# A change to a kernel

A Trainium2 kernel in raw Bass. Each change is traced through the code before it is run; then its result is given, and at the end why.

## The inputs

From the reference program:

~~~python
D_MODEL = 1024
BATCH = 1
SEQ = 128
DEPTH = 2
DEC_BATCH = 1
DEC_SEQ = 512
PAST_LEN = 128
GRID_W = 64
Q_BLOCK = 128
ROPE_THETA = 10000.0
DIFF_HEADS = 4
DIFF_HEAD_DIM = 64
DIFF_V_DIM = 2 * DIFF_HEAD_DIM
DIFF_QK_WIDTH = DIFF_HEADS * 2 * DIFF_HEAD_DIM
DIFF_WIDTH = DIFF_HEADS * DIFF_V_DIM
GQA_HEADS = 8
GQA_KV_HEADS = 2
GQA_HEAD_DIM = 64
GQA_GROUP = GQA_HEADS // GQA_KV_HEADS
GQA_WIDTH = GQA_HEADS * GQA_HEAD_DIM
GQA_KV_WIDTH = GQA_KV_HEADS * GQA_HEAD_DIM
FOURIER_GROUPS = 4
FOURIER_GROUP_DIM = 128
FOURIER_WIDTH = FOURIER_GROUPS * FOURIER_GROUP_DIM
N_BRANCH = 3
BRANCH_WIDTH = 512
IN_SIZES = (DIFF_QK_WIDTH, DIFF_QK_WIDTH, DIFF_WIDTH, GQA_WIDTH, GQA_KV_WIDTH, GQA_KV_WIDTH,
            FOURIER_WIDTH, N_BRANCH * D_MODEL)
IN_COLS = sum(IN_SIZES)
PEER_HEADS = 8
PEER_KEYS = 128
PEER_EXPERTS = PEER_KEYS * PEER_KEYS
PEER_QUERY_DIM = 128
PEER_HALF = PEER_QUERY_DIM // 2
PEER_TOPK = 16
PEER_CHUNK = 128
DEEPNORM_ALPHA = (2 * DEPTH) ** 0.25
def setup_inputs(seed: int = 0) -> dict:
    key = jax.random.key(seed)
    ks = jax.random.split(key, 24)
    def nrm(k, shape, scale):
        return jax.random.normal(k, shape, jnp.float32) * scale
    d = D_MODEL
    return {
        'x_prompt': nrm(ks[0], (BATCH, SEQ, d), 1.0),
        'x_sample': nrm(ks[1], (DEC_BATCH, DEC_SEQ, d), 1.0),
        'cache_diff_k': nrm(ks[2], (DEC_BATCH, DEPTH, PAST_LEN, DIFF_HEADS, 2 * DIFF_HEAD_DIM), 1.0),
        'cache_diff_v': nrm(ks[3], (DEC_BATCH, DEPTH, PAST_LEN, DIFF_HEADS, DIFF_V_DIM), 1.0),
        'cache_gqa_k': nrm(ks[4], (DEC_BATCH, DEPTH, PAST_LEN, GQA_KV_HEADS, GQA_HEAD_DIM), 1.0),
        'cache_gqa_v': nrm(ks[5], (DEC_BATCH, DEPTH, PAST_LEN, GQA_KV_HEADS, GQA_HEAD_DIM), 1.0),
        'c': nrm(ks[6], (DEC_BATCH, d), 1.0),
        'c_ctx': nrm(ks[7], (d,), 1.0),
        'w_mod': nrm(ks[8], (DEPTH, d, 6 * d), 0.5 * d ** -0.5),
        'b_mod': nrm(ks[9], (DEPTH, 6 * d), 0.01),
        'w_in': nrm(ks[10], (DEPTH, d, IN_COLS), d ** -0.5),
        'diff_lam': nrm(ks[11], (DEPTH, 4, DIFF_HEAD_DIM), 0.1),
        'diff_norm_g': 1.0 + nrm(ks[12], (DEPTH, DIFF_V_DIM), 0.01),
        'q_norm_g': 1.0 + nrm(ks[13], (DEPTH, GQA_HEAD_DIM), 0.01),
        'k_norm_g': 1.0 + nrm(ks[14], (DEPTH, GQA_HEAD_DIM), 0.01),
        'w_branch': nrm(ks[15], (DEPTH, N_BRANCH, BRANCH_WIDTH, d), DEEPNORM_BETA * BRANCH_WIDTH ** -0.5),
        'w_out': nrm(ks[16], (DEPTH, d, d), DEEPNORM_BETA * d ** -0.5),
        'ln_g': 1.0 + nrm(ks[17], (DEPTH, 2, d), 0.01),
        'ln_b': nrm(ks[18], (DEPTH, 2, d), 0.01),
        'peer_wq': nrm(ks[19], (DEPTH, d, PEER_HEADS * PEER_QUERY_DIM), d ** -0.5),
        'peer_subkeys': nrm(ks[20], (DEPTH, PEER_HEADS, 2, PEER_KEYS, PEER_HALF), PEER_HALF ** -0.5),
        'peer_u': nrm(ks[21], (DEPTH, PEER_EXPERTS, d), d ** -0.5),
        'peer_v': nrm(ks[22], (DEPTH, PEER_EXPERTS, d), DEEPNORM_BETA),
    }
def setup_inputs(seed=0):
    import zlib
    import numpy as np
    out = dict(_drawn_inputs(seed))
    spreads = {}
    factors = {'cache_diff_k': 7.599,
     'cache_diff_v': 7.265,
     'cache_gqa_k': 8.0,
     'cache_gqa_v': 8.0,
     'b_mod': 3.993,
     'diff_lam': 8.0,
     'diff_norm_g': 8.0,
     'q_norm_g': 8.0,
     'k_norm_g': 5.68}
    for name, (base, spread) in spreads.items():
        noise = np.random.default_rng([zlib.crc32(name.encode()), seed]).standard_normal(out[name].shape)
        drawn = base * np.exp(spread * noise) if base else spread * noise
        out[name] = __import__('jax').numpy.asarray(drawn.astype(out[name].dtype))
    for name, factor in factors.items():
        out[name] = (out[name] * factor).astype(out[name].dtype)
    return out
~~~

## The kernel

This version passes the check below. Parts that the changes do not touch are left out, as marked.

~~~python
from contextlib import ExitStack
from dataclasses import dataclass
import concourse.bass as bass
from concourse import mybir
from concourse.alu_op_type import AluOpType as ALU
F32 = mybir.dt.float32
F32R = mybir.dt.float32r
U32 = mybir.dt.uint32
BF16 = mybir.dt.bfloat16
ACT = mybir.ActivationFunctionType
AX = mybir.AxisListType
P = 128
D = 1024
KC = D // P
LAYERS = 2
NT = 5
T = NT * P
TILES = ((0, 1, 2), (3, 4))
FIRST = (0, 3)
COLS = (3 * P, 2 * P)
# ... lines 21 to 27 left out
RING = 4
SLOT = 2048
# ... lines 30 to 36 left out
MERGE_A, OUT_A = 37, 55
MERGE_B, WQA, MERGE_B2, OUT_B, SUB, WQB, PEER = 59, 62, 66, 81, 85, 86, 90
NB = KEYS // 2
PER_LAYER = PEER + 2 * NB
def merge_slot(group, n):
    if group == 0:
        return MERGE_A + n
    return MERGE_B + n if n < HALF else MERGE_B2 + n - HALF
def out_slot(group, k):
    return (OUT_A, OUT_B)[group] + k
POSITION = [n % RING for n in range(MERGE_A)] \
# ... lines 48 to 50 left out
FILLS = [POSITION.count(p) for p in range(RING + 1)]
# ... lines 52 to 64 left out
PAIR_STEPS = N_UNIT // 2
TILE_PAIRS = UNITS // 2
N_T = 3 * TILE_PAIRS + 6 * (PAIR_STEPS - TILE_PAIRS)
# ... lines 68 to 75 stand in the diff
NS = 2
ND = NT - NS
TD = ND * P
D0 = NS * P
# ... lines 80 to 89 left out
PHASES = 2 * NS
GB = 8
PER_TURN = 16
TURNS = P // PER_TURN
# ... lines 94 to 115 left out
def out_step(group, k):
    return (0, 4 * len(TILES[0]))[group] + len(TILES[group]) * k
# ... lines 118 to 124 stand in the diff
            return ctx.enter_context(nc.semaphore(name))
        slab_floats = 53200
# ... lines 127 to 139 left out
        sidx, _ = at("sidx", [NS, P], row_at, U32)
        sgate, _ = at("sgate", [NS, P], row_at + NS * P)
# ... lines 142 to 159 left out
        ring, o = at("ring", [RING, SLOT], o)
        ht_at = o
        hT, o = at("hT", [KC, T], o)
# ... lines 163 to 166 left out
        ring_lo, _ = at("ring_lo", [RING, SLOT], ring_at, F32R)
        hT_lo, _ = at("hT_lo", [KC, T], ht_at, F32R)
# ... lines 169 to 193 left out
        ring_4, _ = at("ring_4", [SLOT], ck_at + SLOT)
        ring_4_lo, _ = at("ring_4_lo", [SLOT], ck_at + SLOT, F32R)
        rot, _ = at("rot", [4, 1024], tmp_at)
        in_hi = [at("in_hi0", [SLOT], f_at, F32R)[0],
                 at("in_hi1", [SLOT], tmp_at + 4224, F32R)[0]]
# ... lines 199 to 203 left out
        mhi = [at("mhi0", [SLOT], z_at + 3 * D, F32R)[0], at("mhi1", [SLOT], ck_at, F32R)[0]]
        sg, t = at("sg", [2, T], tmp_at + 3840 + 2 * D)
        mtmp, t = at("mtmp", [T], t)
# ... lines 207 to 252 left out
        qT2_a, _ = at("qT2_a", [8, COLS[0]], k_at)
# ... lines 254 to 274 left out
        set_a = Picked(work_a, pairs_a, whole_a, cand16_a, sif16_a, sv_a, si_a, sif_a, idx_a, pv_a, pi_a, pif_a, pw_a, pm_a)
        set_c = Picked(work_a, pairs_a, whole_a, cand16_a, sif16_a, sv_a, si_a, sif_a, idx, pv_a, pi_a, pif_a, pw_a, pm_a)
        set_b = Picked(work, pairs, whole, cand16, sif16, sv, si, sif, idx, pv, pi, pif, pw, pm)
# ... lines 278 to 291 left out
        hT_hi, o = at("hT_hi", [KC, TD], q2_at, F32R)
# ... lines 293 to 298 left out
        ring_hi[1], o = at("ring_hi1", [SLOT], score_at, F32R)
# ... lines 300 to 324 left out
        slot_full = [sem(f"slot_full{i}") for i in range(RING + 1)]
# ... lines 326 to 374 left out
        h_hi_ready = sem("h_hi_ready")
        h_lo_ready = sem("h_lo_ready")
# ... lines 377 to 382 stand in the diff
        mT_hi_ready = sem("mT_hi_ready")
        mT_lo_ready = sem("mT_lo_ready")
        mg_full = sem("mg_full")
        sg_ready = sem("sg_ready")
        mg_done = sem("mg_done")
        out_full = sem("out_full")
# ... lines 389 to 408 left out
        hhi_ready = sem("hhi_ready")
# ... lines 410 to 430 left out
        def wait_slot(eng, l, n, extra=0):
            p = POSITION[n]
            eng.wait_ge(slot_full[p], 16 * (l * FILLS[p] + POSITION[:n].count(p) + 1 + extra))
# ... lines 434 to 438 left out
        for g in range(2):
            merges = []
            for n in range(6):
                done = 24 * g + 4 * n
                merges += [(mg_full, N_MG, done + 2), (mg_full, N_MG, done + 4), (mg_full, N_MG, done + 4)]
            outs = [(out_full, N_OUT, out_step(g, k + 1)) for k in range(4)]
            if g == 0:
                last_use += merges + outs
            else:
                last_use += merges[:HALF] + [(q_full, N_Q, 4 + k + 1) for k in range(4)] + merges[HALF:] + outs
# ... lines 449 to 461 left out
        def split_slot(group, g):
            return out_slot(group, g - 12) if g >= 12 else merge_slot(group, 3 * (g // 2) + 2 * (g % 2))
        def slot_at(n):
            return ring_4[:, :] if POSITION[n] == RING else ring[:, POSITION[n], :]
        def slot_lo_at(n):
            return ring_4_lo[:, :] if POSITION[n] == RING else ring_lo[:, POSITION[n], :]
        @block.sync
        def _(sp):
            def load(l, n):
# ... lines 471 to 478 stand in the diff
                    elif RING not in POSITION[:n] and POSITION[n] == RING:
                        sp.wait_ge(o_full, layer_at(l, N_UNIT, N_UNIT))
                    else:
# ... lines 482 to 493 stand in the diff
                                 ).then_inc(g_loaded[u], 16)
                sp.wait_ge(g_stored[0], layer_at(l, 16 * ND, 16 * ND))
                sp.wait_ge(g_early, 16 * (l + 1))
                load_g(0, 0)
                load_g(1, 1)
                sp.wait_ge(h_full, layer_at(l, 2 * NB, 2))
                sp.wait_ge(g_stored[1], layer_at(l, 16 * ND, 16 * ND))
                load(l, PEER + RING)
                with sp.Fori(0, NB // 2 - 2) as i:
                    for u in range(4):
                        b2 = u // 2
                        if u % 2 == 0:
                            sp.wait_ge(h_full, l * (2 * NB) + i * 4 + 2 * (b2 + 2))
                        else:
                            sp.wait_ge(v_full, l * NB + i * 2 + (b2 + 1))
                        sp.dma_start(ring[:, (RING + 1 + u) % RING, :],
                                     weights[bass.ds(l * PER_LAYER + i * 4 + (PEER + RING + 1 + u), 1)]
                                     .rearrange("o p f -> (o p) f")
                                     ).then_inc(slot_full[(RING + 1 + u) % RING], 16)
                        if u % 2 == 0:
                            sp.wait_ge(weighed, l * NB + i * 2 + (b2 + 1))
                            load_g(i * 2 + (2 + b2), b2)
                for s in range(2 * NB - 3, 2 * NB):
                    old = s - RING
                    if old % 2:
                        sp.wait_ge(h_full, layer_at(l, 2 * NB, 2 * ((old + 1) // 2 + 1)))
                    else:
                        sp.wait_ge(v_full, layer_at(l, NB, old // 2))
                    load(l, PEER + s)
                    if s < 2 * NB - 1:
                        b = s - (2 * NB - 3) + NB - 2
                        sp.wait_ge(weighed, layer_at(l, NB, b - 1))
                        load_g(b, b % 2)
            sp.wait_ge(layer_done, LAYERS)
            sp.dma_start(y.rearrange("t p d -> p t d"), x[:, :, :]).then_inc(y_stored, 16)
            sp.wait_ge(y_stored, 16)
        @block.gpsimd
        def _(pool):
# ... lines 532 to 534 left out
            for l in range(LAYERS):
# ... lines 536 to 542 left out
                pool.dma_start(one(x_wait).rearrange("o t p d -> p (o t) d"), x[:, :, :]).then_inc(x_away, 16)
                for k in range(N_IN):
                    p = POSITION[IN_SLOT[k]]
# ... lines 546 to 548 left out
                pool.wait_ge(blk_ready, layer_at(l, N_BLK, 2))
                pool.dma_start(one(new_gk).rearrange("o p n -> (o p) n"), zk[:, 0, :]).then_inc(kv_stored, 16)
                pool.wait_ge(z_ready, layer_at(l, N_Z, 5 * 9))
# ... lines 552 to 571 stand in the diff
                    if n == GB // 2:
                        pool.wait_ge(g_stored[1], layer_at(l, 16 * ND, 16 * ND))
                    if n >= GB:
# ... lines 575 to 580 left out
                for phase in range(PHASES):
                    if phase % 2 == 0:
                        pool.wait_ge(sidx_ready, layer_at(l, NS, phase // 2 + 1))
# ... lines 584 to 591 left out
        def _(pe):
# ... lines 593 to 599 left out
            with pe.Fori(0, LAYERS) as l:
                def three(out, a_hi, a_lo, b_hi, b_lo, first, final):
                    mm(out, a_hi, b_hi, start=first, stop=False)
                    mm(out, a_hi, b_lo, start=False, stop=False)
                    return mm(out, a_lo, b_hi, start=False, stop=final)
# ... lines 605 to 623 left out
                def ln_turn(part, src, tiles, first=0):
                    for t in tiles:
                        pe.wait_ge(xn_ready, layer_at(l, 10, 5 * part + t + 1))
                        for h in range(2):
# ... lines 628 to 633 left out
                            for c in range(4):
                                last = turn(bank(ln_bank(part, t, h), c * P, c * P + P),
                                            src[:, t - first, (4 * h + c) * P:(4 * h + c + 1) * P])
# ... lines 637 to 646 left out
                def project(k):
                    pe.wait_ge(in_lo_ready, layer_at(l, N_IN, k + 1))
                    w_hi = in_hi[k % 2][:, :].rearrange("p (k n) -> p k n", k=KC)
                    w_lo = ring_lo[:, POSITION[IN_SLOT[k]], :].rearrange("p (k n) -> p k n", k=KC)
# ... lines 651 to 816 left out
                def merge(group, j):
                    pos, half, dc = j // 8, j % 8 // 4, j % 4
                    n = BRANCHES[pos]
                    slot = merge_slot(group, 6 * pos + 3 * half + 1)
                    wb = slot_at(slot).rearrange("p (c n) -> p c n", c=4)
# ... lines 822 to 829 stand in the diff
                        pe.wait_ge(out_done, layer_at(l, N_OUT, out_step(0, 4) - 3 + j))
                    elif group and j < 6:
                        pe.wait_ge(mg_done, layer_at(l, N_MG, 24 + j - 3))
                    elif j >= 2:
                        pe.wait_ge(mg_done, layer_at(l, N_MG, 24 * group + j - 1))
# ... lines 835 to 842 left out
                    group_sum(y_part, wb[:, :, dc * P:dc * P + P], src).then_inc(mg_full, 1)
                def group_sum(out, a, b):
                    return group(out, [(a[:, c, :], b[:, c, :]) for c in range(4)])
                def project_out(grp):
                    pe.wait_ge(mg_done, layer_at(l, N_MG, 24 * grp + 23))
                    tiles = TILES[grp]
                    for k in range(4):
                        pe.wait_ge(olo_ready, layer_at(l, N_OLO, 4 * grp + k + 1))
                        w_hi = mhi[k % 2][:, :].rearrange("p (c n) -> p c n", c=KC)
                        w_lo = slot_lo_at(out_slot(grp, k)).rearrange("p (c n) -> p c n", c=KC)
                        for t in tiles:
                            i = t - tiles[0]
                            j = len(tiles) * k + i
                            if j >= 4:
                                pe.wait_ge(out_done, layer_at(l, N_OUT, out_step(grp, 0) + j - 3))
# ... lines 858 to 863 left out
                            last.then_inc(out_full, 1)
                def score_tile(t):
                    pe.wait_ge(qcur2_ready, l * len(TILES[1]) + t - TILES[1][0] + 1)
                    pe.wait_ge(score_ready, l * NT + t)
                    keys = ring[:, POSITION[SUB], 0:1024].rearrange("p (h n) -> p h n", h=HEADS)
# ... lines 869 to 874 left out
                def score_early(t):
                    if t:
                        pe.wait_ge(score_ready, layer_at(l, NT, t))
                    for h in range(HEADS):
                        for p in range(2):
                            r = slice(64 * p, 64 * p + 64)
                            last = mm(PS[:, 2048 + 1024 * p + h * P:2048 + 1024 * p + h * P + P],
                                      qT2_a[r, h, t * P:t * P + P], keys_a[r, h, :], start=True, stop=True)
                    last.then_inc(sc_full, 1)
                def queries(slot, j0, toks):
                    size = toks.stop - toks.start
                    for k in range(4):
# ... lines 887 to 891 left out
                        for n in range(2):
                            last = group(bank(b, c0 + n * size, c0 + n * size + size),
                                         [(w[:, c, n * P:n * P + P], hT[:, c, toks]) for c in range(KC)])
                        last.then_inc(q_full, 1)
                def tokens_first(t):
                    if t:
                        pe.wait_ge(htok_ready, layer_at(l, 2 * NS, 2 * t))
                    for h in range(2):
                        for c in range(4):
                            last = turn(bank(2 + h, c * P, c * P + P), hT[:, 4 * h + c, t * P:t * P + P])
# ... lines 902 to 912 left out
                for j in range(24):
                    merge(1, j)
                    if j == 3:
# ... lines 916 to 919 left out
                        pe.wait_ge(mg_done, layer_at(l, N_MG, 24 + 4))
# ... lines 921 to 1011 left out
        def _(act):
# ... lines 1013 to 1018 left out
            with act.Fori(0, LAYERS) as l:
# ... lines 1020 to 1042 left out
                def in_slot_hi(k):
                    if k < N_IN:
                        wait_slot(act, l, IN_SLOT[k])
                        nc.scalar.copy(in_hi[k % 2][:, :], ring[:, POSITION[IN_SLOT[k]], :]).then_inc(in_hi_ready, 1)
# ... lines 1047 to 1051 left out
                for t in range(NT):
# ... lines 1053 to 1058 left out
                    nc.scalar.copy(of_tile(h_hi, t), hT[:, :, t * P:t * P + P]).then_inc(h_hi_ready, 1)
                    if t == 2:
                        in_slot_hi(1)
                def project(k):
                    for t in range(NT):
# ... lines 1064 to 1069 left out
                        elif k == 2:
# ... lines 1071 to 1126 left out
                dft_out1(0)
                for k in range(1, 5):
                    dft_out1(k)
# ... lines 1130 to 1138 stand in the diff
                    act.wait_ge(mx_ready, layer_at(l, N_UNIT, g + 1))
                    s0 = 1536 * (g % 2)
                    for m in range(2):
# ... lines 1142 to 1144 left out
                def probs_out(g, m):
# ... lines 1146 to 1149 left out
                    for part in range(1 if t == 0 else 2):
# ... lines 1151 to 1153 left out
                        elif (part == 0) == fifth_first:
# ... lines 1155 to 1161 left out
                for d in range(0, N_UNIT, 2):
# ... lines 1163 to 1165 left out
                    if d == 8:
                        slot_hi(0, 0)
# ... lines 1168 to 1172 left out
                def merged_hi(group, c):
                    act.wait_ge(mg_done, layer_at(l, N_MG, 24 * group + 16 + c + 1))
# ... lines 1175 to 1179 left out
                def sigmoids(group, j):
                    act.wait_ge(mg_full, layer_at(l, N_MG, 24 * group + j + 1))
# ... lines 1182 to 1188 stand in the diff
                def restore(group):
                    for t in TILES[group]:
                        act.dma_start(x_mix[:, t, :], x_wait[bass.ds(l, 1), t].rearrange("o p d -> p (o d)")).then_inc(x_back[t], 16)
                    merged_hi(group, 7)
                    for g in (14, 15):
                        act.wait_ge(out_full, layer_at(l, N_OUT, out_step(group, g - 13)))
                        slot_hi(group, g)
                def queries_out(dst, j):
                    act.wait_ge(q_full, layer_at(l, N_Q, (j | 1 if j < 4 else j) + 1))
                    k = 2 * (j % 4)
                    size = dst.shape[2]
                    b, c0 = query_at(j, size)
                    nc.scalar.copy(dst[:, k:k + 2, :], bank(b, c0, c0 + 2 * size).rearrange("p (h n) -> p h n", h=2)
                                   ).then_inc(q_ready, 1)
                def expand_indices(t, b):
                    act.wait_ge(sif_ready, l * NT + t + 1)
                    nc.scalar.copy(b.sif16[:, :, :, :], b.sif[:, :, :].unsqueeze(3).broadcast_to([P, 16, TOPK, TOPK])
                                   ).then_inc(sif16_ready, 1)
                def exp_best(t, b):
                    act.wait_ge(best_ready, l * NT + t + 1)
                    A(b.pw[:, :, :], b.pv[:, :, :], ACT.Exp).then_inc(exp_ready, 1)
                slot_hi(0, 1)
                for j in range(24):
# ... lines 1212 to 1222 left out
                        rows_out(1)
                    sigmoids(0, j)
# ... lines 1225 to 1236 stand in the diff
                for j in range(24):
                    sigmoids(1, j)
                    if j == 1:
                        modulate(1, (0, 1))
                    if j == 3:
# ... lines 1242 to 1252 stand in the diff
                    if j in (8, 12):
                        t = (j - 8) // 4
                        for h in range(2):
                            act.wait_ge(htok_full, layer_at(l, 2 * NS, 2 * t + h + 1))
                            nc.scalar.copy(hT[:, 4 * h:4 * h + 4, t * P:t * P + P],
                                           bank(2 + h).rearrange("p (c n) -> p c n", c=4)).then_inc(htok_ready, 1)
                    if j == 13:
                        expand_indices(1, set_a)
                    if j == 16:
                        exp_best(1, set_a)
                restore(1)
                root(9, 4, 3)
# ... lines 1265 to 1270 stand in the diff
                def query_tile(t):
                    act.wait_ge(sc_full, l * NT + t)
# ... lines 1273 to 1275 left out
                def split_hi(s, n):
                    act.wait_ge(slot_full[s], 16 * (l * FILLS[s] + n + (POSITION[:PEER].count(s) + 1)))
                    nc.scalar.copy(ring_hi[s][:, :], ring[:, s, :]).then_inc(hi_ready, 1)
# ... lines 1279 to 1293 stand in the diff
                        def gate_quad(i, q):
                            act.wait_ge(oh_ready, l * N_QUAD + t * QUADS + i * 4 + (q + 1))
# ... lines 1296 to 1300 left out
                        def quad_out(i, u):
                            act.wait_ge(quad_full, l * N_QUAD + t * QUADS + i * 4 + (16 * half + u + 1))
                            nc.scalar.copy(st[:, :, bass.ds(i * 16 + 4 * u, 4)],
                                           bank(4 + u).rearrange("p (t j) -> p j t", t=4)).then_inc(quad_ready, 1)
                        if half == 0:
                            gate_quad(0, 0)
                            gate_quad(0, 1)
                        with act.Fori(0, 4 - half) as i:
                            for u in range(4):
                                gate_quad(i, 16 * half + u + 2)
                                quad_out(i, u)
                        if half:
# ... lines 1313 to 1316 left out
                        act.wait_ge(quad_ready, l * N_QUAD + t * QUADS + 16 * (half + 1))
                        parts = ((0, EARLY), (EARLY, NB)) if final and half == 1 else ((0, NB),)
                        for b0, b1 in parts:
                            act.dma_start(
                                gate_matrix.rearrange("b p (g n) -> p b g n", g=2 * ND)[:, b0:b1, bass.ds(t * 2 + half, 1), :]
                                .rearrange("p b g n -> p b (g n)"),
# ... lines 1323 to 1328 stand in the diff
                    expand_tile(t)
                expand_tile(ND - 1, final=True)
# ... lines 1331 to 1342 left out
                def picked_gelu(s):
                    act.wait_ge(picked_ready, layer_at(l, NS, s + 1))
                    A(weight[:, :], picked[:, :], ACT.Gelu).then_inc(picked_act, 1)
                def block_of(i, u):
                    b = i * 2 + u
                    gelu(b)
                    split_hi((3 + 2 * u) % RING, i + (3 + 2 * u) // RING)
                    weight_hi(b, u)
                    split_hi((4 + 2 * u) % RING, i + (4 + 2 * u) // RING)
                act.wait_ge(g_stored[0], layer_at(l, 16 * ND, 16 * ND))
                split_hi(2, 0)
                gelu(0, False)
                split_hi(3, 0)
                weight_hi(0, 0)
                split_hi(0, 1)
                block_of(0, 1)
                for phase in range(PHASES):
                    first, final = phase * TURNS, phase * TURNS + TURNS
                    with act.Fori(max(first, 1), min(final, NB // 2 - 1)) as i:
# ... lines 1362 to 1366 left out
                split_hi(3, NB // 2 - 1)
# ... lines 1368 to 1372 left out
        def _(dve):
# ... lines 1374 to 1385 left out
            with dve.Fori(0, LAYERS) as l:
# ... lines 1387 to 1405 left out
                def h_low(t):
                    ts = slice(t * P, t * P + P)
                    dve.wait_ge(h_hi_ready, layer_at(l, NT, t + 1))
                    tt(hT_lo[:, :, ts], hT[:, :, ts], of_tile(h_hi, t).bitcast(F32), ALU.subtract).then_inc(h_lo_ready, 1)
# ... lines 1410 to 1440 left out
                for t in range(NT):
                    dve.wait_ge(xT_full, layer_at(l, N_XT, 2 * t + 2))
                    for c in range(4):
                        k = 4 + c
                        s = 0 if t == 0 else 1
                        last = ts_(hT[:, k, t * P:t * P + P], bank(4 + (2 * t + 1) % 4, c * P, c * P + P),
# ... lines 1447 to 1498 left out
                mod_add(5)
                dve.wait_ge(kv_stored, 64 * (l + 1))
# ... lines 1501 to 1507 stand in the diff
                    dve.wait_ge(s_full, layer_at(l, N_UNIT, g + 1))
                    s0 = 1536 * (g % 2)
# ... lines 1510 to 1564 left out
                def gated(group, j):
                    size = COLS[group]
                    dve.wait_ge(sg_ready, layer_at(l, N_MG, 24 * group + j + 1))
# ... lines 1568 to 1581 left out
                def mixed_in(group, j):
# ... lines 1583 to 1588 left out
                    dve.wait_ge(out_full, layer_at(l, N_OUT, out_step(group, 0) + j + 1))
# ... lines 1590 to 1600 left out
                def renormed(t, k):
                    inverse_root(k, [t])
                    post_norm(x_mix, lnr, [t])
                    dve.drain()
                    for h in range(2):
                        nc.vector.bn_stats(stats[:, t, h, :], x[:, t, 512 * h:512 * h + 512])
# ... lines 1607 to 1744 left out
                def listed(t):
                    chosen(t, set_a, sgate[:, t, :])
# ... lines 1747 to 1750 left out
                def pick(t, gates, expanded):
                    best_eight(t, set_b, late)
                    dve.wait_ge(tile_expanded, expanded)
                    found_eight(set_b, late, 0)
                    found_eight(set_b, late, 1)
                    next_eight(set_b)
                    found_next(set_b)
                    pair_sums(set_b)
                    pairs_found(set_b)
                    pairs_next(set_b)
                    places(set_b)
                    looked_up(t, set_b)
                    return chosen(t, set_b, gates)
                def hidden(n):
                    t, b = n // 11, set_a
                    step = n % 11
                    if step == 0:
                        best_eight(t, b, early)
                    if step in (1, 2):
                        found_eight(b, early, step - 1)
                    if step == 3:
                        next_eight(b)
                    if step == 4:
                        found_next(b)
                    if step == 5:
                        pair_sums(b)
                    if step == 6:
                        pairs_found(b)
                    if step == 7:
                        pairs_next(b)
                    if step == 8:
                        places(b)
                    if step == 9:
                        looked_up(t, b)
                    if step == 10:
                        listed(t)
# ... lines 1787 to 1797 stand in the diff
                        hidden(16)
                    if j == 14:
                        hidden(17)
                        hidden(18)
                    if 15 <= j < 21:
                        hidden(j + 4)
                merged_lo(1, 6)
# ... lines 1805 to 1811 stand in the diff
                for t in TILES[1]:
                    normalise(t, xn2[:, t - FIRST[1], :]).then_inc(xn_ready, 1)
                for n in range(25, 32):
                    hidden(n)
                chosen(2, set_c, idx[:, 2, :]).then_inc(idx_ready, 1)
# ... lines 1817 to 1833 left out
                with dve.Fori(1, ND) as t:
                    pick(t + NS, idx[:, 2, :], l * ND + t + 1).then_inc(idx_ready, 1)
                    expand(t)
                dve.wait_ge(hhi_ready, l + 1)
                tt(hT_lo[:, :, D0:T], hT[:, :, D0:T], hT_hi[:, :, :].bitcast(F32), ALU.subtract).then_inc(hlo_ready, 1)
# ... lines 1839 to 1841 left out
                sums = [acc[:, 0, :].rearrange("p (c n) -> p c n", c=KC), acc[:, 1, :].rearrange("p (c n) -> p c n", c=KC),
                        spare[:, :].rearrange("p (c n) -> p c n", c=KC), hT[:, :, 0:P]]
# ... lines 1844 to 1853 left out
                def rows_of(phase, turn, c):
# ... lines 1855 to 1859 left out
                    if phase % 2 == 0:
                        hs = hT[:, :, s * P:s * P + P]
# ... lines 1862 to 1865 left out
                def two_blocks(phase, i, final=False):
                    if phase % 2:
                        copy(weight16[:, :], weight[:, bass.ds((i - phase * TURNS) * PER_TURN, PER_TURN)])
                    for u in range(2):
# ... lines 1870 to 1876 left out
                        if not (final and u == 1):
# ... lines 1878 to 1881 left out
                        if not (final and u == 1):
# ... lines 1883 to 1903 left out
                for phase in range(PHASES):
                    first, final = phase * TURNS, phase * TURNS + TURNS
# ... lines 1906 to 1909 left out
                    if phase % 2 == 0:
                        copy(pick16[:, :], pick16[:, :]).then_inc(picked_ready, 1)
                        dve.wait_ge(picked_act, layer_at(l, NS, phase // 2 + 1))
# ... lines 1913 to 1927 left out
                for t in range(ND):
                    stt(x[:, NS + t, :], x[:, NS + t, :], ALPHA, mixed[:, t, :], ALU.mult, ALU.add)
                dve.drain()
                for t in range(NS, NT):
# ... lines 1932 to 1939 left out
def constants(np):
# ... lines 1941 to 1961 left out
    dft = [(g(ang) / np.sqrt(f(4 * P))).astype(np.float32).reshape(4, P, 4 * P).transpose(1, 0, 2).reshape(P, SLOT)
           for g in (np.cos, np.sin)]
    return table, dft
def weight_stream(np, w_mod, w_in, w_branch, w_out, peer_wq, peer_subkeys, peer_u, peer_v, dft):
    out = np.zeros((LAYERS, PER_LAYER, P, SLOT), np.float32)
    def columns(w, c0, width=256):
        return w[:, c0:c0 + width].reshape(-1, P, width).transpose(1, 0, 2).reshape(P, -1)
    for l in range(LAYERS):
# ... lines 1970 to 1976 left out
        for group in range(2):
            for pos, n in enumerate((2, 0, 1)):
                for half in range(2):
                    m = 6 * pos + 3 * half
# ... lines 1981 to 1983 left out
                    s[merge_slot(group, m + 1)] = columns(branch, 512 * half, 512)
                    for g in range(2):
                        s[merge_slot(group, m + 2 * g)] = columns(w_in[l], 2816 + n * D + 512 * half + 256 * g)
            for k in range(4):
                s[out_slot(group, k)] = columns(w_out[l], 256 * k)
        for k in range(4):
            s[WQA + k] = s[WQB + k] = columns(peer_wq[l], 256 * k)
        s[SUB, :, 0:1024] = peer_subkeys[l].transpose(1, 3, 0, 2).reshape(P, 1024)
        u = peer_u[l].reshape(P, NB, 2, KC, P).transpose(1, 4, 3, 2, 0).reshape(NB, P, SLOT)
        v = peer_v[l].reshape(P, NB, 2, D).transpose(1, 0, 2, 3).reshape(NB, P, SLOT)
# ... lines 1994 to 1997 left out
    return out.reshape(LAYERS * PER_LAYER, P, SLOT)
def build(nc):
    def dram(name, shape, kind):
        return nc.dram_tensor(name, shape, F32, kind=kind).ap()
    ins = {n: dram(n, s, "ExternalInput") for n, s in (
        ("weights", (LAYERS * PER_LAYER, P, SLOT)), ("u_rows", (LAYERS * EXPERTS, D)),
# ... lines 2004 to 2006 left out
    outs = {n: dram(n, s, "ExternalOutput") for n, s in (
        ("y", (NT, P, D)), ("new_dk", (LAYERS, P, 512)), ("new_dv", (LAYERS, P, 512)),
# ... lines 2009 to 2015 stand in the diff
    rows = np.concatenate([i["diff_lam"].reshape(LAYERS, 256), i["q_norm_g"], i["k_norm_g"], i["diff_norm_g"]], 1)
    b = i["b_mod"]
# ... lines 2018 to 2033 left out
def kernel(**inputs):
# ... lines 2035 to 2042 left out
    return (y[0:1], y[1:].reshape(1, 512, D),
            r["new_dk"].reshape(1, LAYERS, P, 4, P), r["new_dv"].reshape(1, LAYERS, P, 4, P),
            r["new_gk"].reshape(1, LAYERS, P, 2, 64), r["new_gv"].reshape(1, LAYERS, P, 2, 64))
~~~

## The check

Each version is built for the chip and then run in the instruction-level simulator with its race detector on. The run must end, and the outputs must be finite and agree with the reference within bounds. A version can fail by a data race, a semaphore race, a deadlock, NaN or inf, wrong values, a read of memory that it has not written, or a refusal by the build. The simulator fills memory that was never written with NaN and refuses most reads of bytes that still belong to an earlier tile.

## Change 1, to the kernel above

~~~diff
--- before.py
+++ after.py
@@ -68,8 +68,8 @@
 N_BR = NT
 N_MG = 48
 N_OUT = 20
-N_MHI = 32
-N_MLO = 24
+N_SPLITS = 12
+N_MHI = 20
 N_OLO = 8
 N_MT = 2 * KC
 N_Q = 12
@@ -118,7 +118,7 @@
 def layer_at(l, per_layer, n):
     return l * per_layer + n
 def trunk(nc, weights, u_rows, v_rows, consts, x_in, cond, bcol, rows, lnrows, cache_k, cache_v, x_wait,
-          y, new_dk, new_dv, new_gk, new_gv, gate_matrix):
+          y, new_dk, new_dv, new_gk, new_gv, gate_matrix, gate_splits):
     ctx = ExitStack()
     with ctx:
         def sem(name):
@@ -377,6 +377,9 @@
         in_hi_ready = sem("in_hi_ready")
         in_lo_ready = sem("in_lo_ready")
         mhi_ready = sem("mhi_ready")
+        mhi_full = [sem(f"mhi_full{i}") for i in range(2)]
+        hi_stored = sem("hi_stored")
+        lo_stored = sem("lo_stored")
         mlo_ready = sem("mlo_ready")
         olo_ready = sem("olo_ready")
         keys_full = sem("keys_full")
@@ -471,8 +474,25 @@
                 sp.dma_start(slot_at(n),
                              weights[bass.ds(l * PER_LAYER + n, 1)].rearrange("o p f -> (o p) f")
                              ).then_inc(slot_full[POSITION[n]], 16)
+            def store_lo(l, g):
+                sp.wait_ge(mlo_ready, layer_at(l, N_SPLITS, g + 1))
+                sp.dma_start(gate_splits[2 * g + 1], slot_lo_at(split_slot(0, g)).bitcast(F32)).then_inc(lo_stored, 16)
+            def load_hi(l, g):
+                if g < 2:
+                    sp.wait_ge(out_full, layer_at(l, N_OUT, out_step(0, g + 3)))
+                else:
+                    sp.wait_ge(mg_full, layer_at(l, N_MG, 24 + 2 * (g - 1)))
+                sp.wait_ge(hi_stored, layer_at(l, 16 * N_SPLITS, 16 * N_SPLITS))
+                sp.dma_start(mhi[g % 2][:, :].bitcast(F32), gate_splits[2 * g]).then_inc(mhi_full[g % 2], 16)
+            def load_lo(l, g):
+                n = split_slot(1, g)
+                sp.wait_ge(lo_stored, layer_at(l, 16 * N_SPLITS, 16 * N_SPLITS))
+                sp.dma_start(slot_lo_at(n).bitcast(F32), gate_splits[2 * g + 1]).then_inc(slot_full[POSITION[n]], 16)
+            split_of = [{split_slot(group, g): g for g in range(N_SPLITS)} for group in range(2)]
             with sp.Fori(0, LAYERS) as l:
                 for n in range(PEER + RING):
+                    if n - 4 in split_of[0]:
+                        store_lo(l, split_of[0][n - 4])
                     if n < RING:
                         if n in (0, RING - 1):
                             sp.wait_ge(ring_free, l * 2 + (1 if n == 0 else 2))
@@ -482,12 +502,28 @@
                         before = max(k for k in range(n) if POSITION[k] == POSITION[n])
                         s, per, value = last_use[before]
                         sp.wait_ge(s, layer_at(l, per, value))
+                        if before in split_of[0]:
+                            sp.wait_ge(lo_stored, layer_at(l, 16 * N_SPLITS, 16 * (split_of[0][before] + 1)))
                     if n == WQA:
                         sp.wait_ge(out_full, layer_at(l, N_OUT, out_step(0, 4)))
                         sp.dma_start(keys_a[:, :, :].rearrange("p h n -> p (h n)"),
                                      weights[bass.ds(l * PER_LAYER + SUB, 1), :, 0:HEADS * P].rearrange("o p f -> (o p) f")
                                      ).then_inc(keys_full, 16)
-                    load(l, n)
+                    for half in range(6):
+                        if n == merge_slot(1, 3 * half + 1):
+                            if half:
+                                load_hi(l, 2 * half)
+                        if n == merge_slot(1, 3 * half + 2):
+                            if half == 0:
+                                load_hi(l, 0)
+                            else:
+                                load_hi(l, 2 * half + 1)
+                    if n == WQA:
+                        load_hi(l, 1)
+                    if n in split_of[1]:
+                        load_lo(l, split_of[1][n])
+                    else:
+                        load(l, n)
                 def load_g(b, u):
                     sp.dma_start(G[:, u, :, :, :].rearrange("p g j t -> p (g j t)"),
                                  gate_matrix[bass.ds(b, 1)].rearrange("o p n -> (o p) n")
@@ -552,20 +588,18 @@
                 pool.dma_start(one(new_dk).rearrange("o p n -> (o p) n"), z[:, 0, 0, :]).then_inc(kv_stored, 16)
                 pool.dma_start(one(new_dv).rearrange("o p n -> (o p) n"), V[:, 0, 0:512]).then_inc(kv_stored, 16)
                 pool.dma_start(one(new_gv).rearrange("o p n -> (o p) n"), V[:, 0, 512:640]).then_inc(kv_stored, 16)
-                def slot_lo(group, g):
-                    n = split_slot(group, g)
-                    pool.wait_ge(mhi_ready, layer_at(l, N_MHI, 16 * group + g + 1))
+                def slot_lo(g):
+                    n = split_slot(0, g)
+                    pool.wait_ge(mhi_ready, layer_at(l, N_MHI, g + 1))
                     nc.gpsimd.tensor_tensor(slot_lo_at(n), slot_at(n), mhi[g % 2][:, :].bitcast(F32),
                                             ALU.subtract).then_inc(mlo_ready, 1)
                 for g in range(10):
-                    slot_lo(0, g)
+                    slot_lo(g)
                 pool.wait_ge(row_full, layer_at(l, 2, 2))
                 pool.dma_start(lnr[:, :, :], lnrows[l * 2:l * 2 + 1].rearrange("o a n -> (o a n)")
                                .partition_broadcast(P)).then_inc(ln1_rows, 16)
                 for g in range(10, 12):
-                    slot_lo(0, g)
-                for g in range(12):
-                    slot_lo(1, g)
+                    slot_lo(g)
                 pool.wait_ge(g_stored[0], layer_at(l, 16 * ND, 16 * ND))
                 def gather(phase, k):
                     n = phase * P + k
@@ -822,8 +856,11 @@
                     g = j // 2
                     size = COLS[group]
                     ts = slice(FIRST[group] * P, FIRST[group] * P + size)
-                    if j % 2 == 0:
-                        pe.wait_ge(mlo_ready, layer_at(l, N_MLO, 12 * group + g + 1))
+                    if j % 2 == 0 and group == 0:
+                        pe.wait_ge(mlo_ready, layer_at(l, N_SPLITS, g + 1))
+                    elif j % 2 == 0:
+                        wait_slot(pe, l, split_slot(1, g))
+                        pe.wait_ge(mhi_full[g % 2], layer_at(l, 8 * N_SPLITS, 16 * (g // 2 + 1)))
                     wg_hi = mhi[g % 2][:, :].rearrange("p (c n) -> p c n", c=KC)
                     wg_lo = slot_lo_at(split_slot(group, g)).rearrange("p (c n) -> p c n", c=KC)
                     if group and j < 4:
@@ -1130,9 +1167,14 @@
                     dft_out2(k - 1)
                 dft_out2(4)
                 def slot_hi(group, g):
-                    n = split_slot(group, g)
+                    n = out_slot(group, g - 12) if g >= 12 else split_slot(group, g)
                     wait_slot(act, l, n)
+                    if group == 0 and 2 <= g < 14:
+                        act.wait_ge(hi_stored, layer_at(l, 16 * N_SPLITS, 16 * (g - 1)))
                     nc.scalar.copy(mhi[g % 2][:, :], slot_at(n)).then_inc(mhi_ready, 1)
+                    if g < 12:
+                        act.wait_ge(mhi_ready, layer_at(l, N_MHI, g + 1))
+                        act.dma_start(gate_splits[2 * g], mhi[g % 2][:, :].bitcast(F32)).then_inc(hi_stored, 16)
                 def exps(g):
                     t, u = unit(g)
                     w = P if t == 0 else 640
@@ -1182,7 +1224,7 @@
                     if j >= 2:
                         act.wait_ge(mg_done, layer_at(l, N_MG, 24 * group + j - 1))
                     A(sg[:, j % 2, 0:COLS[group]], merge_banks(group, j)[1], ACT.Sigmoid).then_inc(sg_ready, 1)
-                    if j % 2 and (group == 0 or j >= 4):
+                    if j % 2 and (group == 0 or j >= 21):
                         slot_hi(group, j // 2 + 2)
                     if j >= 17:
                         merged_hi(group, j - 17)
@@ -1225,12 +1267,8 @@
                     if j == 1:
                         root(2, 20)
                 restore(0)
-                act.wait_ge(out_full, layer_at(l, N_OUT, out_step(0, 3)))
-                slot_hi(1, 0)
                 for t in TILES[0]:
                     root(3 + t, t + 1, t)
-                act.wait_ge(out_full, layer_at(l, N_OUT, out_step(0, 4)))
-                slot_hi(1, 1)
                 for t in TILES[0]:
                     root(6 + t, t + 1, t)
                 act.wait_ge(mod_ready, layer_at(l, 2, 2))
@@ -1242,11 +1280,8 @@
                         for q in range(4):
                             queries_out(qT2_a[:, :, 0:P], q)
                         modulate(1, [2])
-                        for q in range(4, 7):
+                        for q in range(4, 8):
                             queries_out(qT2_a[:, :, P:3 * P], q)
-                        slot_hi(1, 2)
-                        queries_out(qT2_a[:, :, P:3 * P], 7)
-                        slot_hi(1, 3)
                         expand_indices(0, set_a)
                     if j == 5:
                         exp_best(0, set_a)
@@ -1265,6 +1300,7 @@
                 root(10, 5, 4)
                 root(11, NT, 3)
                 modulate(1, TILES[1])
+                expand_indices(2, set_a)
                 for q in range(8, 12):
                     queries_out(qT2, q)
                 act.drain()
@@ -1279,15 +1315,17 @@
                 def expand_tile(t, first=False, final=False):
                     if not final:
                         query_tile(t + (NS + 1))
-                    expand_indices(t + NS, set_c if first else set_b)
-                    exp_best(t + NS, set_c if first else set_b)
+                    else:
+                        nc.scalar.copy(hT_hi[:, :, :], hT[:, :, D0:T]).then_inc(hhi_ready, 1)
+                        split_hi(0, 0)
+                    if first:
+                        exp_best(NS, set_c)
+                    else:
+                        expand_indices(t + NS, set_b)
+                        exp_best(t + NS, set_b)
                     act.wait_ge(idxT_full, l * ND + t + 1)
                     nc.scalar.copy(idxT[:, :, :].rearrange("p a n -> p (a n)"), bank(4, 0, 3 * P)).then_inc(idxT_ready, 1)
                     for half in range(2):
-                        if final and half == 1:
-                            nc.scalar.copy(hT_hi[:, :, :], hT[:, :, D0:T]).then_inc(hhi_ready, 1)
-                            split_hi(0, 0)
-                            split_hi(1, 0)
                         if not first:
                             act.wait_ge(g_stored[half], 16 * (l * ND + t))
                         st = stg[:, half, :, :, :].rearrange("p b j t -> p (b j) t")
@@ -1323,6 +1361,8 @@
                                 stg[:, half, b0:b1, :, :].rearrange("p b j t -> p b (j t)")
                                 ).then_inc(g_early if b1 == EARLY else g_stored[half], 16)
                     nc.scalar.copy(used, const[:, 0:1]).then_inc(tile_expanded, 1)
+                    if final:
+                        split_hi(1, 0)
                 wait_slot(act, l, SUB)
                 expand_tile(0, first=True)
                 with act.Fori(1, ND - 1) as t:
@@ -1501,7 +1541,7 @@
                 dve.wait_ge(f2_full, layer_at(l, N_F, N_F))
                 def out_lo(group, k):
                     n = out_slot(group, k)
-                    dve.wait_ge(mhi_ready, layer_at(l, N_MHI, 16 * group + 12 + k + 1))
+                    dve.wait_ge(mhi_ready, layer_at(l, N_MHI, (12, 16)[group] + k + 1))
                     tt(slot_lo_at(n), slot_at(n), mhi[k % 2][:, :].bitcast(F32), ALU.subtract).then_inc(olo_ready, 1)
                 def maxima(g):
                     w = P if unit(g)[0] == 0 else 640
@@ -1787,11 +1827,9 @@
                 for j in range(24):
                     gated(1, j)
                     if j == 3:
-                        for n in range(6):
+                        dve.wait_ge(lo_stored, layer_at(l, 16 * N_SPLITS, 16 * N_SPLITS))
+                        for n in range(8):
                             hidden(n)
-                    if j == 4:
-                        hidden(6)
-                        hidden(7)
                     if 5 <= j < 13:
                         hidden(j + 3)
                     if j == 13:
@@ -1805,7 +1843,8 @@
                 merged_lo(1, 7)
                 for j in range(8):
                     mixed_in(1, j)
-                renormed(3, 9)
+                    if j == 6:
+                        renormed(3, 9)
                 renormed(4, 10)
                 aggregate(TILES[1])
                 inverse_root(11, TILES[1])
@@ -2009,7 +2048,8 @@
         ("new_gk", (LAYERS, P, P)), ("new_gv", (LAYERS, P, P)))}
     gate_matrix = dram("gate_matrix", (NB, P, 2 * TD), "Internal")
     x_wait = dram("x_wait", (LAYERS, NT, P, D), "Internal")
-    trunk(nc, **ins, **outs, gate_matrix=gate_matrix, x_wait=x_wait)
+    gate_splits = dram("gate_splits", (2 * N_SPLITS, P, SLOT), "Internal")
+    trunk(nc, **ins, **outs, gate_matrix=gate_matrix, x_wait=x_wait, gate_splits=gate_splits)
 def layouts(np, i):
     c = np.ascontiguousarray
     table, dft = constants(np)
~~~

### Trace

1. Hunks in order.
- Constants: `N_SPLITS = 12`, `N_MHI` 32 to 20, `N_MLO` removed.
- `trunk` gains DRAM `gate_splits` [24, 128, 2048]. New semaphores: `mhi_full[0..1]`, `hi_stored`, `lo_stored`.
- SP: `store_lo` (ring lo to `gate_splits[2g+1]`), `load_hi` (into `mhi[g%2]`), `load_lo` (into ring slots), a `lo_stored` wait before a refill.
- Pool: `slot_lo` for group 0 only.
- PE `merge`: group 1 waits on `slot_full` and `mhi_full`.
- ACT `slot_hi`: waits `hi_stored`, stores `mhi` to `gate_splits[2g]`; group 1 copies only for g = 12..15.
- ACT: `queries_out` 4..7 together; `expand_indices(2, set_a)` hoisted; `hT_hi` copy and `split_hi(0/1, 0)` moved.
- DVE: `out_lo` offsets (12, 16); `hidden(0..7)` at j == 3 behind `lo_stored`; `renormed(3, 9)` inside the `mixed_in` loop.

2. Slots. `MERGE_B`=59, `WQA`=62, so HALF=3. Group 0 splits: `3*(g//2)+2*(g%2)` gives slots 37, 39, 40, 42, 43, ..., 52, 54. Group 1: 59, 61, then `66+n-3`: 66, 68, 69, ..., 78, 80.

3. `mhi_ready` count. Group 0: g=0, 1, then j=1,3,...,23 give g=2..13, `restore` gives 14, 15: 16. Group 1: j=21, 23 give g=12, 13, `restore` 14, 15: 4. Total 20 matches `N_MHI`. `out_lo(1,k)` waits 17+k, which is the right copy. `mlo_ready` gets 12 increments, matching `N_SPLITS`.

4. `hi_stored`. Each store is `act.dma_start(gate_splits[2 * g], ...).then_inc(hi_stored, 16)`. The waits are `16 * (g - 1)` for g=2..13. Are two stores in flight when a partial count is awaited?
- `slot_hi(0,0)` issues store 0 at d == 8, with no wait on `hi_stored`.
- `slot_hi(0,1)` has g=1, so the guard `2 <= g < 14` skips the wait. Store 1 is issued with store 0 not yet awaited on ACT.
- `slot_hi(0,2)` waits `hi_stored >= 16`, with stores 0 and 1 both issued and 32 possible.
- `slot_hi(0,3)` waits 32, with stores 0, 1, 2 issued. Store 2 followed a wait for 16 only.
- `slot_hi(0,13)` waits 192 with all 12 issued: exact.
The Trainium skill, DMA: Bandwidth & Descriptors, states that each of up to 16 engines posts its own +1. It adds that with two DMAs in flight on one semaphore, the later one's early increments can fill the count before the earlier one has landed, and that completion is not FIFO per issuing engine. So the wait for 16 at g=2 can be met by a mix of stores 0 and 1. The copy into `mhi[0]` may then overwrite bytes that store 0 still reads. The same holds for g=3..12.

5. Is there an indirect edge that orders store 0 before store 1? SP waits `hi_stored` only at the full 192. Pool waits `mhi_ready`, PE waits `mlo_ready`. No printed line waits on `hi_stored >= 16` before store 1 is issued. The defect is structural: a wait that different increments can meet. Elapsed time between d == 8 and `slot_hi(0,1)` is not an ordering.

6. `lo_stored`. `store_lo(g)` is issued at n = slot+4. The refill wait is `16 * (split_of[0][before] + 1)`. The `POSITION` entries for the merge slots are left out.
- If `before` is n-4, the wait directly follows its own store and names the total issued: exact.
- `ring_4` exists, so `before` can be n-5. Then g=0 (slot 37) is stored at n=41 and awaited at n=42 for 16, with no other store in between. g=1 (slot 39) is stored at n=43; g=2 (slot 40) is stored at n=44, ahead of the wait for 32 at n=44. That wait would also be ambiguous.
Either way this comes no earlier than step 4.

7. `load_hi` ordering into `mhi`.
- g=0 at n=61 waits `out_full` `out_step(0,3)`=9, which ends PE's k=2 read of `mhi[0]`. DVE's `out_lo(0,2)` read is behind PE's `olo_ready` wait.
- g=1 at n=62 waits 12, which ends k=3.
- g=2 waits `mg_full` 26: merges j=0,1 are done, the last readers of `mhi[0]`. g=11 waits 44, merge j=19, the last reader of g=9.
- `mhi_full[u]`: each load follows a PE read that waited for the previous one, so one DMA is in flight. Six loads × 16 = 96 = `8 * N_SPLITS`. PE waits `16*(g//2+1)`: exact.
- `slot_hi(1,12)` at j=21 follows `mg_full` 46, after g=10's readers (j=20,21). g=13 follows 48.

8. Deadlock in SP? `load_hi(2)` sits at n=67 and needs merges j=0,1, fed by slots 59, 60, 61, all loaded earlier. The queries slots 62..65 are loaded before it. `load_hi(3)` at n=68 needs merges j=2,3, which use slot 61, `mhi[1]` and branch slot 60: available. `hi_stored` 192 is reached in group 0. `lo_stored` 192 follows n=58. No cycle among these waits.

9. DRAM reuse. The loads wait for the full 192, so every byte of `gate_splits` is written before its read. Layer 1's store 0 overwrites `gate_splits[0]`, last read by layer 0's `load_hi(0)`. PE awaited that through `mhi_full`, and ACT later waited on `mg_full`. The lo stores follow `mlo_ready`, after `mhi_ready`, down the same chain.

10. Operands. Both DMA sides are F32, so no cast is asked of HWDGE. ACT's store waits on `mhi_ready` g+1, its own copy, which closes the same-engine read after write. Writing F32 by DMA into memory that PE reads as F32R: the Trainium skill does not say whether the build objects.

11. Hoisted `expand_indices(2, set_a)`. It waits `sif_ready` 3 and now precedes `queries_out` 8..11. DVE's `hidden(22..24)` run at j=18..20; `hidden(25..31)` follow the `xn_ready` increments that `modulate(1, TILES[1])` needs. `sif_ready` comes from tile 2's steps, whose bodies are left out. `set_a` and `set_c` share `sif` and `sif16`. The printed order shows no cycle.

12. Removed `slot_hi(1,0..3)` takes along the ACT waits on `out_full` 9 and 12. The `root` calls after them carry their own arguments, and their bodies are left out. `queries_out(…,7)` waits on `q_full` itself.

13. Moved `hT_hi` copy and `split_hi(0,0)`. They now precede `expand_indices` of the final tile. `hT_hi` lies at `q2_at` and `ring_hi[1]` at `score_at`; `split_hi(1,0)` moves later, behind the expansion. The readers of `q2_at` are left out. `renormed(3,9)` at j == 6 follows the four steps j=0,2,4,6 of tile 3, so its input is complete.

14. Ranking. The `hi_stored >= 16` wait at `slot_hi(0,2)` in layer 0, j=1, is the first fault on the printed lines. Stores 0 and 1 share the semaphore with nothing between them. The overwrite of `mhi[0]` under store 0's read is its consequence and could be reported as a data race. A pass needs a checker that treats increments from one queue as ordered. The forecast is a semaphore race on `hi_stored`.

Verdict before the run: it fails with a semaphore race (chance of passing: 27 in 100).

### Result

The version failed with a semaphore race.

~~~text
SemaphoreRace: Activation (I-13700) waits for semaphore $165 hi_stored >= 16, which can be met by Activation (I-13093) (incremented it to 16) and also by Activation (I-13677) (incremented it to 32): on hardware the wait may pass after either.
~~~

## Trying a fix

Step 4 found it: `hi_stored >= 16` (I-13700) is the wait at g = 2, I-13093 store 0, I-13677 store 1. Each parity of g needs its own count. Step 6's `lo_stored` likely has the same slip if `before` is n-5, so it is split too.

~~~diff
--- before.py
+++ after.py
@@ -379,6 +379,6 @@
         mhi_ready = sem("mhi_ready")
         mhi_full = [sem(f"mhi_full{i}") for i in range(2)]
-        hi_stored = sem("hi_stored")
-        lo_stored = sem("lo_stored")
+        hi_stored = [sem(f"hi_stored{i}") for i in range(2)]
+        lo_stored = [sem(f"lo_stored{i}") for i in range(2)]
         mlo_ready = sem("mlo_ready")
         olo_ready = sem("olo_ready")
@@ -477,5 +477,5 @@
             def store_lo(l, g):
                 sp.wait_ge(mlo_ready, layer_at(l, N_SPLITS, g + 1))
-                sp.dma_start(gate_splits[2 * g + 1], slot_lo_at(split_slot(0, g)).bitcast(F32)).then_inc(lo_stored, 16)
+                sp.dma_start(gate_splits[2 * g + 1], slot_lo_at(split_slot(0, g)).bitcast(F32)).then_inc(lo_stored[g % 2], 16)
             def load_hi(l, g):
                 if g < 2:
@@ -483,9 +483,9 @@
                 else:
                     sp.wait_ge(mg_full, layer_at(l, N_MG, 24 + 2 * (g - 1)))
-                sp.wait_ge(hi_stored, layer_at(l, 16 * N_SPLITS, 16 * N_SPLITS))
+                sp.wait_ge(hi_stored[g % 2], layer_at(l, 8 * N_SPLITS, 8 * N_SPLITS))
                 sp.dma_start(mhi[g % 2][:, :].bitcast(F32), gate_splits[2 * g]).then_inc(mhi_full[g % 2], 16)
             def load_lo(l, g):
                 n = split_slot(1, g)
-                sp.wait_ge(lo_stored, layer_at(l, 16 * N_SPLITS, 16 * N_SPLITS))
+                sp.wait_ge(lo_stored[g % 2], layer_at(l, 8 * N_SPLITS, 8 * N_SPLITS))
                 sp.dma_start(slot_lo_at(n).bitcast(F32), gate_splits[2 * g + 1]).then_inc(slot_full[POSITION[n]], 16)
             split_of = [{split_slot(group, g): g for g in range(N_SPLITS)} for group in range(2)]
@@ -504,5 +504,6 @@
                         sp.wait_ge(s, layer_at(l, per, value))
                         if before in split_of[0]:
-                            sp.wait_ge(lo_stored, layer_at(l, 16 * N_SPLITS, 16 * (split_of[0][before] + 1)))
+                            g = split_of[0][before]
+                            sp.wait_ge(lo_stored[g % 2], layer_at(l, 8 * N_SPLITS, 16 * (g // 2 + 1)))
                     if n == WQA:
                         sp.wait_ge(out_full, layer_at(l, N_OUT, out_step(0, 4)))
@@ -1171,9 +1172,9 @@
                     wait_slot(act, l, n)
                     if group == 0 and 2 <= g < 14:
-                        act.wait_ge(hi_stored, layer_at(l, 16 * N_SPLITS, 16 * (g - 1)))
+                        act.wait_ge(hi_stored[g % 2], layer_at(l, 8 * N_SPLITS, 16 * (g // 2)))
                     nc.scalar.copy(mhi[g % 2][:, :], slot_at(n)).then_inc(mhi_ready, 1)
                     if g < 12:
                         act.wait_ge(mhi_ready, layer_at(l, N_MHI, g + 1))
-                        act.dma_start(gate_splits[2 * g], mhi[g % 2][:, :].bitcast(F32)).then_inc(hi_stored, 16)
+                        act.dma_start(gate_splits[2 * g], mhi[g % 2][:, :].bitcast(F32)).then_inc(hi_stored[g % 2], 16)
                 def exps(g):
                     t, u = unit(g)
@@ -1828,5 +1829,6 @@
                     gated(1, j)
                     if j == 3:
-                        dve.wait_ge(lo_stored, layer_at(l, 16 * N_SPLITS, 16 * N_SPLITS))
+                        for i in range(2):
+                            dve.wait_ge(lo_stored[i], layer_at(l, 8 * N_SPLITS, 8 * N_SPLITS))
                         for n in range(8):
                             hidden(n)
~~~

Each parity counts six stores, 96 a layer. Before store g, ACT waits for store g-2 on the same semaphore, and the refill waits on SP do likewise for the lo stores, so every counted value has one source. Two more semaphores are needed, and the number in use is not printed. The main risk is a second fault hidden by the first, in the reused areas or the hoisted `expand_indices(2, set_a)`; a pass is still the likelier end. Chance of passing: 77 in 100.

The patched version passed the check.

The run confirms the patched waits in the simulator; the patched version was not run on a chip. The patch cures the fault: at each `slot_hi` wait on `hi_stored[g % 2]`, the count awaited is all that has been issued on that semaphore. It keeps the change whole and still lets two stores be in flight, one from each `mhi` buffer. The `lo_stored` half rests on a guess at the left-out `POSITION` entries and was not run alone, so its need is not proven.

## Why change 1 failed

A count of 16 names a DMA only where every other increment of the same semaphore is ordered after the wait or after that DMA's own increments; store 1's increments were ordered after neither the wait at g = 2 nor store 0's. The Trainium skill, DMA: Bandwidth & Descriptors, gives the reason: each DMA engine posts its own +1. A chip is exposed too: the copy into `mhi[0]` could overwrite bytes that store 0 has yet to read, depending on timing (not run). Before the change `mhi` was never stored to DRAM, so these copies waited for the load of their ring slot but had no store to wait for.

The trace in hindsight. The forecast was right. Step 4 decided it by following g = 0, 1, 2 past the guard `2 <= g < 14`, and step 5 found no indirect edge. One detail of step 8 is false: merges j = 0, 1 of group 1 read slots 59 and 60 and `mhi[0]`, which is loaded at n = 61; slot 61 itself feeds j = 2, 3. Its conclusion stands.

The result settles step 14's doubt: the checker does not treat the increments of these two stores from ACT on `hi_stored` as ordered. The patched version keeps the bitcast loads, the hoisted `expand_indices(2, set_a)` and the moved `hT_hi` copy, so steps 10, 11 and 13 close for the build and simulator only. Step 6 rested on left-out `POSITION` entries; no message shows whether the single `lo_stored` raced. Steps 11 to 13 rested on left-out bodies, step 2 on an inferred `HALF`.

To carry over. When a change adds DMAs out of alternating buffers that increment one semaphore, list at every wait below the total issued which DMAs are still unawaited, starting with the first trips that a guard exempts from waiting. One semaphore per buffer, with each DMA issued after the wait for its predecessor, makes every wait exact.
